# A change to a kernel

A Trainium2 kernel in Tile. Each change is traced through the code before it is run; then its result is given, and at the end why.

## The inputs

From the reference program:

~~~python
D_MODEL = 1024
BATCH = 1
SEQ = 512
DEPTH = 2
HEAD_DIM = 64
MIX_WIDTH = D_MODEL
N_HEADS_DIL = (MIX_WIDTH // 2) // HEAD_DIM
DIL_CONFIGS = ((128, 1), (512, 4), (2048, 16))
N_HEADS_MLA = (MIX_WIDTH // 2) // HEAD_DIM
MLA_NOPE = HEAD_DIM
MLA_ROPE = HEAD_DIM // 2
MLA_V = HEAD_DIM
Q_LORA = D_MODEL // 4
KV_LORA = D_MODEL // 8
D_FF = 4 * D_MODEL
ROPE_THETA = 10000.0
EPS = 1e-6
Q_BLOCK = 128
NEG_INF = -1e30
IN_SPLITS = (N_HEADS_DIL * HEAD_DIM, N_HEADS_DIL * HEAD_DIM, N_HEADS_DIL * HEAD_DIM, Q_LORA, KV_LORA, MLA_ROPE)
W_IN_COLS = sum(IN_SPLITS)
kernel_name = 'hybrid_dilated_mla_adaln_encoder'
_drawn_inputs = setup_inputs
def setup_inputs(seed: int = 0) -> dict:
    key = jax.random.key(seed)
    k = jax.random.split(key, 21)
    Ld = DEPTH
    f32 = jnp.float32
    def nrm(i, shape, fan_in, mult=1.0):
        return jax.random.normal(k[i], shape, f32) * (mult * fan_in ** -0.5)
    def gain(i, shape):
        return 1.0 + 0.02 * jax.random.normal(k[i], shape, f32)
    x = jax.random.normal(k[0], (BATCH, SEQ, D_MODEL), f32)
    c = jax.random.normal(k[1], (BATCH, D_MODEL), f32)
    offs = jax.random.randint(k[2], (BATCH, 1), 0, 1024, dtype=jnp.int32)
    positions = jnp.arange(SEQ, dtype=jnp.int32)[None, :] + offs
    return {
        'x': x,
        'c': c,
        'positions': positions,
        'w_mod': nrm(3, (Ld, D_MODEL, 6 * D_MODEL), D_MODEL, 0.5),
        'b_mod': 0.01 * jax.random.normal(k[4], (Ld, 6 * D_MODEL), f32),
        'g_norm_mix': gain(5, (Ld, D_MODEL)),
        'w_in': nrm(6, (Ld, D_MODEL, W_IN_COLS), D_MODEL),
        'g_q_dil': gain(7, (Ld, HEAD_DIM)),
        'g_k_dil': gain(8, (Ld, HEAD_DIM)),
        'g_cq': gain(9, (Ld, Q_LORA)),
        'w_q_up': nrm(10, (Ld, Q_LORA, N_HEADS_MLA * (MLA_NOPE + MLA_ROPE)), Q_LORA),
        'g_ckv': gain(11, (Ld, KV_LORA)),
        'w_kv_up': nrm(12, (Ld, KV_LORA, N_HEADS_MLA * (MLA_NOPE + MLA_V)), KV_LORA),
        'g_q_nope': gain(13, (Ld, MLA_NOPE)),
        'g_q_rope': gain(14, (Ld, MLA_ROPE)),
        'g_k_nope': gain(15, (Ld, MLA_NOPE)),
        'g_k_rope': gain(16, (Ld, MLA_ROPE)),
        'w_out': nrm(17, (Ld, MIX_WIDTH, D_MODEL), MIX_WIDTH),
        'g_norm_mlp': gain(18, (Ld, D_MODEL)),
        'w_mlp_in': nrm(19, (Ld, D_MODEL, D_FF), D_MODEL),
        'w_mlp_out': nrm(20, (Ld, D_FF, D_MODEL), D_FF),
    }
def setup_inputs(seed=0):
    import zlib
    import numpy as np
    out = dict(_drawn_inputs(seed))
    spreads = {}
    factors = {'g_norm_mix': 8.0,
     'g_q_dil': 8.0,
     'g_k_dil': 8.0,
     'g_cq': 8.0,
     'g_ckv': 8.0,
     'g_q_nope': 8.0,
     'g_q_rope': 8.0,
     'g_k_nope': 8.0,
     'g_k_rope': 8.0,
     'g_norm_mlp': 4.457}
    for name, (base, spread) in spreads.items():
        noise = np.random.default_rng([zlib.crc32(name.encode()), seed]).standard_normal(out[name].shape)
        drawn = base * np.exp(spread * noise) if base else spread * noise
        out[name] = jnp.asarray(drawn.astype(out[name].dtype))
    for name, factor in factors.items():
        out[name] = (out[name] * factor).astype(out[name].dtype)
    return out
~~~

## The kernel

This version passes the check below.

~~~python
import math
from contextlib import ExitStack
import numpy as np
import concourse.bass as bass
import concourse.tile as tile
from concourse import mybir
from concourse._compat import with_exitstack
F32 = mybir.dt.float32
F32R = mybir.dt.float32r
I32 = mybir.dt.int32
AF = mybir.ActivationFunctionType
OP = mybir.AluOpType
AX = mybir.AxisListType
L = 2
D = 1024
S = 512
H = 8
EPS = 1e-6
NQ, NR = 64, 32
W_C = 416
CFGS = ((128, 1), (512, 4), (2048, 16))
SLOPES = [2.0 ** (-8.0 * (h + 1) / H) for h in range(H)]
C_BMOD, C_GMIX, C_GMLP, C_GQD, C_GKD, C_GCQ, C_GCKV, C_GQN, C_GKN, N_COL = 0, 48, 56, 64, 65, 66, 68, 69, 70, 71
NRM = (('AAGG', 'GAGA'), ('GAGA', 'GAVG'))
TUNE = dict(
    F0=(0, 0), F1=(6.4, 2.33), T0=(3.23, 2.08), T1=(8.8, 8.8), M0=(0, 0), M1=(4, 4), M2=(4.1, 4.1),
    M3=(6.5, 6.55), LD0=(5, 5), LD1=(9, 9), LM=(6.45, 7.11), LO=(7.2, 7.2), OD0=(3.1, 3.1), OD1=(5.1, 5.1),
    OL0=(3.5, 3.5), OL1=(10.04, 10.04), MV0=(1.5,), MV1=(3.75,), MV2=(5.37,), MV3=(8,), MV4=(0.62,),
    MV5=(6.55,), MP0=(3.45,), MP1=(8.6,), W0=(13.54,), W1=(29.5,), W2=(33,),
)
@with_exitstack
def trunk(ctx: ExitStack, tc: tile.TileContext, a):
    nc = tc.nc
    tn = lambda k: TUNE[k][min(lay[0], len(TUNE[k]) - 1)]
    lay = [0]
    V, A, G, T, SY = nc.vector, nc.scalar, nc.gpsimd, nc.tensor, nc.sync
    const = ctx.enter_context(tc.tile_pool(name="const", bufs=1))
    pool = ctx.enter_context(tc.tile_pool(name="pool", bufs=1))
    psum = ctx.enter_context(tc.tile_pool(name="psum", bufs=1, space=bass.MemoryType.PSUM))
    dram = ctx.enter_context(tc.tile_pool(name="dram", bufs=1, space=bass.MemoryType.DRAM))
    uid = [0]
    def nm(p):
        uid[0] += 1
        return f"{p}{uid[0]}"
    BUFS = dict(h=8, qk=8, ot=8, pt=4, zz=2, raw=3, wh=4, wl=4, P=3, b=2, s=2, o=1, st=9, hs=9,
                mm=4, sc=2, tr=2)
    def t4(tag, shape, dt=F32R):
        return pool.tile(list(shape), dt, tag=tag, bufs=BUFS[tag], name=nm(tag))
    def s2(shape=(128, 512), dt=F32, tag="s"):
        return pool.tile(list(shape), dt, tag=tag, bufs=BUFS[tag], name=nm(tag))
    def small(n, tag="st"):
        return pool.tile([128, n], F32, tag=tag, bufs=BUFS[tag], name=nm(tag))
    def ps(tag, shape=(128, 512)):
        return psum.tile(list(shape), F32, tag=tag, bufs=BUFS[tag], name=nm(tag))
    def f(ap):
        return ap.bitcast(F32)
    def rot(i):
        return const.tile([128, 4, 2, 16], F32, tag=f"rot{i}", name=nm("rot"))
    def col(n, name):
        return const.tile([128, n], F32, name=nm(name))
    posc = const.tile([128, 4], I32, name="posc")
    inv = col(16, "inv")
    posr = s2([128, S], I32)
    A.dma_start(posc, a["pos"].rearrange("(t p) -> p t", p=128))
    A.dma_start(inv, bass.AP(tensor=a["inv"].tensor, offset=a["inv"].offset, ap=[[0, 128], [1, 16]]))
    A.dma_start(posr, bass.AP(tensor=a["pos"].tensor, offset=a["pos"].offset, ap=[[0, 128], [1, S]]))
    cs = col(8, "cs")
    SY.dma_start(cs, a["c"].rearrange("(k p) -> p k", p=128))
    ident = const.tile([128, 128], F32, name="ident")
    SY.dma_start(ident, a["ident"])
    xT = [const.tile([128, S], F32, name=f"x{j}") for j in range(8)]
    for j in range(8):
        SY.dma_start(xT[j], a["xT"][j])
    cols = [col(N_COL, f"cols{l}") for l in range(L)]
    SY.dma_start(cols[0], a["cols"][0])
    ones = const.tile([128, 128], F32, name="ones")
    V.memset(ones, 1.0)
    epsc = col(1, "eps")
    V.memset(epsc, EPS)
    def exp_tables():
        pre = A.preload_act_table_set("natural_log_exp_and_others")
        tc.keep_in_program_order(pre)
        ctx.enter_context(tc.issue_after(pre.ins))
    exp_tables()
    e = small(8)
    A.activation(e, cs, AF.Exp, scale=-1.0)
    V.tensor_scalar(e, e, 1.0, None, op0=OP.add)
    V.reciprocal(e, e)
    V.tensor_tensor(cs, cs, e, op=OP.mult)
    cb = const.tile([128, D], F32, name="cb")
    cbp = [ps("tr") for _ in range(2)]
    for i in range(2):
        dg = s2([128, 4, 128], tag="P")
        for k in range(4):
            V.tensor_scalar(dg[:, k], ident, cs[:, 4 * i + k:4 * i + k + 1], None, op0=OP.mult)
        T.matmul(cbp[i], ones, dg.rearrange("p k c -> p (k c)"), start=True, stop=True)
    sines = const.tile([128, 2, 4, 16], F32, name="sines")
    sin, cos = sines[:, 0], sines[:, 1]
    pf = col(4, "pf")
    def rotary():
        G.tensor_copy(pf, posc)
        ang, kf, w_ = sin, cos, s2([128, 4, 16])
        for t in range(4):
            G.tensor_scalar(ang[:, t], inv, pf[:, t:t + 1], 0.0, op0=OP.mult, op1=OP.add)
        G.tensor_scalar(kf, ang, 1.0 / (2 * math.pi), 12582912.0, op0=OP.mult, op1=OP.add)
        G.tensor_scalar(kf, kf, -12582912.0, 0.0, op0=OP.add, op1=OP.add)
        c1 = 6.28125
        c2 = float(np.float32(np.round((2 * math.pi - c1) * 2.0 ** 20) / 2.0 ** 20))
        c3 = 2 * math.pi - c1 - c2
        for cc in (c1, c2, c3):
            G.tensor_scalar(w_, kf, -cc, 0.0, op0=OP.mult, op1=OP.add)
            G.tensor_tensor(ang, ang, w_, op=OP.add)
        PI_ = 3.1415925
        G.tensor_scalar(ang, ang, PI_, -PI_, op0=OP.min, op1=OP.max)
        A.activation(kf, ang, AF.Abs)
        G.tensor_scalar(kf, kf, -1.0, math.pi / 2, op0=OP.mult, op1=OP.add)
    modc = [col(48, f"mod{l}") for l in range(L)]
    amix = [col(8, f"am{l}") for l in range(L)]
    amlp = [col(8, f"al{l}") for l in range(L)]
    def mod_load(l, i, tag):
        w = t4(tag, [128, D], F32)
        SY.dma_start(w, a["wmod"][l, i])
        return w
    def mod_block(l, i, tag="raw", pool_=False, pin=False):
        out = modc[l][:, i:i + 1]
        w = mod_load(l, i, tag)
        if pool_:
            G.tensor_tensor(w, w, cb, op=OP.mult)
            A.activation(w, w, AF.Copy, accum_out=out)
        else:
            r = V.scalar_tensor_tensor(w, w, 1.0, cb, op0=OP.mult, op1=OP.mult, accum_out=out)
            if pin:
                tc.keep_in_program_order(r)
    def mod_gate(l, second):
        i = 24 * second + 16
        V.tensor_tensor(modc[l][:, i:i + 8], modc[l][:, i:i + 8], cols[l][:, C_BMOD + i:C_BMOD + i + 8], op=OP.add)
    def mod_norm(l, second):
        b0 = 24 * second
        for i in (b0, b0 + 8):
            V.tensor_tensor(modc[l][:, i:i + 8], modc[l][:, i:i + 8], cols[l][:, C_BMOD + i:C_BMOD + i + 8], op=OP.add)
        g0 = C_GMLP if second else C_GMIX
        V.scalar_tensor_tensor((amlp if second else amix)[l], modc[l][:, b0 + 8:b0 + 16], 1.0,
                               cols[l][:, g0:g0 + 8], op0=OP.add, op1=OP.mult)
    gb0 = col(8, "gb0")
    V.scalar_tensor_tensor(gb0, cols[0][:, C_BMOD + 8:C_BMOD + 16], 1.0, cols[0][:, C_GMIX:C_GMIX + 8], op0=OP.add, op1=OP.mult)
    mraw = const.tile([128, 2, 16], F32, name="mraw")
    def first_norm(j):
        am, sh, t = amix[0][:, j:j + 1], modc[0][:, j:j + 1], small(2)
        gain = cols[0][:, C_GMIX + j:C_GMIX + j + 1]
        A.activation(t[:, 0:1], mraw[:, 0, 8 + j:9 + j], AF.Identity, bias=gb0[:, j:j + 1], scale=gain)
        A.activation(t[:, 1:2], mraw[:, 0, j:j + 1], AF.Identity, bias=cols[0][:, C_BMOD + j:C_BMOD + j + 1])
        A.activation(am, mraw[:, 1, 8 + j:9 + j], AF.Identity, bias=t[:, 0:1], scale=gain)
        A.activation(sh, mraw[:, 1, j:j + 1], AF.Identity, bias=t[:, 1:2])
    modq = []
    def queue_mod(l, second, gate):
        b0 = 24 * second + (16 if gate else 0)
        n = 8 if gate else 16
        for i in range(n):
            def fn(i=i, **kw):
                mod_block(l, b0 + i, **kw)
                if i == n - 1:
                    mod_gate(l, second) if gate else mod_norm(l, second)
            modq.append(fn)
    for l, second, gate in ((0, 0, 1), (0, 1, 0), (0, 1, 1), (1, 0, 0), (1, 0, 1), (1, 1, 0), (1, 1, 1)):
        queue_mod(l, second, gate)
    def next_mod(**kw):
        if modq:
            modq.pop(0)(**kw)
    def rsqrt_tiny(v, n, bank):
        y, t, r = bank[:, 512 - n:512], small(n), small(n)
        A.activation(t, v, AF.Ln, bias=epsc)
        A.activation(y, t, AF.Exp, scale=-0.5)
        V.scalar_tensor_tensor(t, v, EPS, y, op0=OP.add, op1=OP.mult)
        V.scalar_tensor_tensor(t, t, -0.5, y, op0=OP.mult, op1=OP.mult)
        V.scalar_tensor_tensor(r, t, 1.5, y, op0=OP.add, op1=OP.mult)
        return r
    def split(raw, n, tags=("wh", "wl"), keep=False):
        hi, lo = t4(tags[0], [128, 1024])[:, :n], t4(tags[1], [128, 1024])[:, :n]
        ra = A.activation(hi, raw, AF.Copy)
        rg = G.tensor_tensor(lo, raw, f(hi), op=OP.subtract)
        if keep:
            tc.keep_in_program_order(ra)
            tc.keep_in_program_order(rg)
        return hi, lo
    def load(src, n, raw="raw", keep=False):
        raw = t4(raw, [128, 1024], F32)[:, :n]
        r = SY.dma_start(raw, src)
        if keep:
            tc.keep_in_program_order(r)
        return raw
    def load_split(src, n, keep=False, tags=("wh", "wl")):
        return split(load(src, n, keep=keep), n, tags, keep=keep)
    def mm3(out, sh, sl, mh, ml, first, last):
        T.matmul(out, sh, mh, start=first, stop=False)
        T.matmul(out, sl, mh, start=False, stop=False)
        T.matmul(out, sh, ml, start=False, stop=last)
    HALF = [slice(0, 256), slice(256, 512)]
    def inv_rms(p, v, t):
        A.activation(t, p, AF.Ln, bias=epsc, scale=1.0 / D)
        V.tensor_scalar(v, p, 1.0 / D, EPS, op0=OP.mult, op1=OP.add)
        A.activation(p, t, AF.Exp, scale=-0.5)
        V.tensor_tensor(t, v, p, op=OP.mult)
        V.scalar_tensor_tensor(t, t, -0.5, p, op0=OP.mult, op1=OP.mult)
        V.scalar_tensor_tensor(p, t, 1.5, p, op0=OP.add, op1=OP.mult)
    def square_sum(acc, hf):
        part = ps("sc")[:, :256]
        A.activation(part, xT[0][:, hf], AF.Square)
        for j in range(1, 8):
            sq = s2([128, 256])
            A.activation(sq, xT[j][:, hf], AF.Square)
            V.tensor_tensor(acc if j == 7 else part, part, sq, op=OP.add)
    def norm_chunk(j, hf, y, A_, b_, hh, hl, on_pool):
        n = hf.stop - hf.start
        u = s2([128, n], tag="b") if on_pool else ps("sc")[:, :n]
        hi, lo = hh[j // 2][:, j % 2, hf], hl[j // 2][:, j % 2, hf]
        ga, be = A_[:, j:j + 1], b_[:, j:j + 1]
        if on_pool:
            V.tensor_tensor(u, xT[j][:, hf], y, op=OP.mult)
            A.activation(hi, u, AF.Identity, bias=be, scale=ga)
            G.tensor_scalar(u, u, ga, be, op0=OP.mult, op1=OP.add)
            G.tensor_tensor(lo, u, f(hi), op=OP.subtract)
        else:
            V.scalar_tensor_tensor(u, xT[j][:, hf], ga, y, op0=OP.mult, op1=OP.mult)
            A.activation(hi, u, AF.Identity, bias=be)
            V.scalar_tensor_tensor(lo, u, be, f(hi), op0=OP.add, op1=OP.subtract)
    def norm(hf, A_, b_, hh, hl):
        w = s2([128, 2, 256], tag="P")
        acc, v = s2([128, 256], tag="P"), w[:, 0]
        t = w[:, 1]
        square_sum(acc, hf)
        p = ps("tr")
        y, y0 = p[:, 0:256], p[:, 256:512]
        T.matmul(y, ones, acc, start=True, stop=True)
        V.tensor_scalar(v, y, 1.0 / D, EPS, op0=OP.mult, op1=OP.add)
        A.activation(t, v, AF.Ln)
        A.activation(y0, t, AF.Exp, scale=-0.5)
        V.tensor_tensor(t, v, y0, op=OP.mult)
        V.scalar_tensor_tensor(t, t, -0.5, y0, op0=OP.mult, op1=OP.mult)
        V.scalar_tensor_tensor(y, t, 1.5, y0, op0=OP.add, op1=OP.mult)
        for j in range(8):
            norm_chunk(j, hf, y, A_, b_, hh, hl, j % 2)
    def new_h():
        hh, hl = [], []
        for i in range(4):
            hh.append(t4("h", [128, 2, S]))
            hl.append(t4("h", [128, 2, S]))
        return hh, hl
    bias_d = [dram.tile([4, 128, S], F32, name=f"bias{h}") for h in range(8)]
    def positions():
        part = []
        for src, n, tile_ in ((posr, S, lambda dt: t4("ot", [128, 2, S], dt)),
                              (posc, 4, lambda dt: const.tile([128, 2, 4], dt, name=nm("pc")))):
            it = tile_(I32)
            V.tensor_scalar(it[:, 0], src, 16, None, op0=OP.arith_shift_right)
            V.tensor_scalar(it[:, 1], src, 65535, None, op0=OP.bitwise_and)
            ft = it.bitcast(F32) if n == S else tile_(F32)
            V.tensor_copy(ft, it)
            part.append(ft)
        row, clm = part
        V.tensor_scalar(clm[:, 0], clm[:, 0], -65536.0, None, op0=OP.mult)
        V.tensor_scalar(clm[:, 1], clm[:, 1], -1.0, None, op0=OP.mult)
        return row, clm
    def distances(row, clm):
        dist = [t4("ot", [128, 2, S], F32) for _ in range(2)]
        for qb in range(4):
            d, t = dist[qb // 2][:, qb % 2], s2()
            tc.keep_in_program_order(G.tensor_scalar(d, row[:, 0], 65536.0, clm[:, 0, qb:qb + 1], op0=OP.mult, op1=OP.add))
            G.tensor_scalar(t, row[:, 1], 1.0, clm[:, 1, qb:qb + 1], op0=OP.mult, op1=OP.add)
            G.tensor_tensor(d, d, t, op=OP.add)
        return dist
    def head(l, h, hd, score, bias, vals, o):
        pt = [(t4("pt", [128, 4, 256]), t4("pt", [128, 4, 256])) for _ in range(2)]
        for qb in range(4):
            sc = ps("sc")
            score(hd, sc, qb)
            m, l_, r_ = (small(1, "hs") for _ in range(3))
            P = s2(tag="P")
            if bias:
                b = s2(tag="b")
                if l == 0:
                    dist, g = bias
                    A.activation(b, dist[qb // 2][:, qb % 2], AF.Abs, scale=SLOPES[h])
                    G.tensor_tensor(b, b, g[:, 384 - 128 * qb:896 - 128 * qb], op=OP.add)
                    SY.dma_start(bias_d[h][qb], b)
                else:
                    SY.dma_start(b, bias_d[h][qb])
                V.tensor_tensor_reduce(P, sc, b, op0=OP.add, op1=OP.min, scale=1.0, scalar=3e38, accum_out=m)
                A.activation(P, P, AF.Exp, bias=m, scale=-1.0, accum_out=l_)
            else:
                V.tensor_reduce(m, sc, axis=AX.X, op=OP.max, negate=True)
                A.activation(P, sc, AF.Exp, bias=m, scale=1.0, accum_out=l_)
            V.reciprocal(r_, l_)
            e_ = NRM[l][bool(bias)][qb]
            if e_ == "A":
                A.activation(P, P, AF.Copy, scale=r_)
            elif e_ == "V":
                V.tensor_scalar(P, P, r_, None, op0=OP.mult)
            else:
                G.tensor_scalar(P, P, r_, 0.0, op0=OP.mult, op1=OP.add)
            tr = ps("tr", (128, 4, 128))
            for kc in range(4):
                T.transpose(tr[:, kc], P[:, kc * 128:(kc + 1) * 128], ident)
            c0 = (qb % 2) * 128
            hi, lo = (t[:, :, c0:c0 + 128] for t in pt[qb // 2])
            A.activation(hi, tr, AF.Copy)
            V.tensor_tensor(lo, tr, f(hi), op=OP.subtract)
            yield
        po = ps("tr")
        for qh in range(2):
            for kc in range(4):
                for w in range(2):
                    T.matmul(po[:, HALF[qh]], vals(hd, kc), pt[qh][w][:, kc], start=(kc == 0 and w == 0), stop=(kc == 3 and w == 1))
        r = slice(64 * hd, 64 * hd + 64)
        A.activation(o[r], po[64:128], AF.Copy)
        V.tensor_tensor(o[r], po[0:64], o[r], op=OP.add)
        yield
    hh, hl = new_h()
    bias0 = None
    for l in range(L):
        cl = cols[l]
        lay[0] = l
        def hx(t, k, c0, c1):
            return t[k // 2][:, k % 2, c0:c1]
        OT = []
        sm = (NQ + NR) ** -0.5
        kcol, mcol = col(1, "kcol"), col(1, "mcol")
        def gains():
            V.tensor_tensor(kcol, cl[:, C_GQD:C_GQD + 1], cl[:, C_GKD:C_GKD + 1], op=OP.mult)
            V.tensor_scalar(kcol, kcol, -(64.0 ** -0.5), None, op0=OP.mult)
            V.memset(mcol, sm)
            V.tensor_tensor(mcol[:64], cl[:64, C_GQN:C_GQN + 1], cl[:64, C_GKN:C_GKN + 1], op=OP.mult)
            V.tensor_scalar(mcol[:64], mcol[:64], sm, None, op0=OP.mult)
        def group(src, n):
            ws = {}
            def put(i, hi, lo):
                ws[i] = (hi.rearrange("p (k n) -> p k n", k=2), lo.rearrange("p (k n) -> p k n", k=2))
            def load(i, keep=False, tags=("wh", "wl")):
                put(i, *load_split(src[i], 2 * n, keep, tags))
            def step(bank, k, tb):
                mm3(bank, hx(hh, k, tb * 128, tb * 128 + 128), hx(hl, k, tb * 128, tb * 128 + 128),
                    ws[k // 2][0][:, k % 2], ws[k // 2][1][:, k % 2], k == 0, k == 7)
            return [lambda i=i, **kw: load(i, **kw) for i in range(4)], step, put
        def blocks(w, n, step, chain, tags=("mm",) * 4):
            for tb in range(4):
                st = {}
                def mm(k, tb=tb, st=st):
                    if k == 0:
                        st["b"] = ps(tags[tb])
                    step(st["b"][:, :n], k, tb)
                w["mm"].append([lambda k=k, mm=mm: mm(k) for k in range(8)])
                w["chain"].append(lambda tb=tb, st=st: chain(tb, st["b"]))
        def dil_prep(pr, k_outer=False):
            w = dict(mm=[], chain=[])
            w["load"], step, w["put"] = group(a["win"][l, pr], 384)
            R = {}
            def chain(tb, bank):
                half, t = tb // 2, tb % 2
                if tb == 0:
                    R["QS"], R["KH"], R["KL"] = (t4("qk", [128, 2, S]) for _ in range(3))
                    R["VD"] = t4("qk", [128, 4, 2, 2, 64])
                if t == 0:
                    R[half] = t4("pt" if pr == 0 else "zz", [128, 2, 4, 2, 64], F32)
                nb = 2 if l == 0 else 1
                if t == 0 or nb == 1:
                    R["sq"], R["bank"] = s2([128, 4 * nb, 64]), []
                sq, got = R["sq"], R["bank"]
                got.append((t, bank))
                A.activation(sq[:, 4 * len(got) - 4:4 * len(got)].rearrange("p h d -> p (h d)"), bank[:, 0:256],
                             AF.Square, scale=1.0 / 8)
                def values():
                    src = bank[:, 256:384].rearrange("p (h d) -> p h d", h=2)
                    vt = R["VD"][:, tb]
                    A.activation(vt[:, :, 0], src, AF.Copy)
                    V.tensor_tensor(vt[:, :, 1], src, f(vt[:, :, 0]), op=OP.subtract)
                if nb == 2:
                    values()
                if len(got) == nb:
                    v = small(4 * nb)
                    V.tensor_reduce(v, sq, axis=AX.X, op=OP.add)
                    rs = rsqrt_tiny(v, 4 * nb, bank)
                    for u, (t_, bk) in enumerate(got):
                        src = bk[:, 0:256].rearrange("p (h o d) -> p h o d", h=4, o=1).to_broadcast([128, 4, 2, 64])
                        scl = rs[:, 4 * u:4 * u + 4].rearrange("p (h o d) -> p h o d", o=1, d=1).to_broadcast([128, 4, 2, 64])
                        V.tensor_tensor(R[half][:, t_], src, scl, op=OP.mult)
                if nb == 1:
                    values()
            def tail(half):
                dq = R[half]
                for is_k in range(2):
                    tr = ps("mm", (128, 2, 2, 128))
                    for hd in range(2):
                        for t in range(2):
                            T.transpose(tr[:, hd, t], dq[:, t, 2 * is_k + hd].rearrange("p a b -> p (a b)"), ident)
                    src = tr.rearrange("p h t c -> p h (t c)")
                    if is_k:
                        kh, kl = R["KH"][:, :, HALF[half]], R["KL"][:, :, HALF[half]]
                        A.activation(kh, src, AF.Copy, scale=kcol)
                        V.scalar_tensor_tensor(kl, src, kcol, f(kh), op0=OP.mult, op1=OP.subtract)
                    else:
                        q = R["QS"][:, :, HALF[half]]
                        A.activation(q, src, AF.Copy)
                        V.tensor_tensor(q[64:128], src[64:128], f(q[64:128]), op=OP.subtract)
            def score(hd, sc, qb):
                q = R["QS"][:, hd, qb * 128:(qb + 1) * 128]
                T.matmul(sc, q, R["KH"][:, hd], start=True, stop=False)
                T.matmul(sc, q, R["KL"][:, hd], start=False, stop=True)
            w["score"], w["vals"] = score, lambda hd, kc: R["VD"][:, kc, hd].rearrange("p a b -> p (a b)")
            w["tail"] = [lambda half=half: tail(half) for half in range(2)]
            if k_outer:
                w["step"], w["do_chain"] = step, chain
            else:
                blocks(w, 384, step, chain, ("mm", "mm", "sc", "sc") if pr == 0 else ("mm",) * 4)
            return w
        def rope_tables(src, is_k):
            g = const.tile([128, NR], F32, tag="gr", name=nm("gr"))
            SY.dma_start(g, bass.AP(tensor=src.tensor, offset=src.offset, ap=[[0, 128], [1, NR]]))
            C = rot(2 * is_k)
            Sn = rot(2 * is_k + 1)
            ga = g[:, 0:16].rearrange("p (o d) -> p o d", o=1).to_broadcast([128, 4, 16])
            gb = g[:, 16:32].rearrange("p (o d) -> p o d", o=1).to_broadcast([128, 4, 16])
            tc.keep_in_program_order(G.tensor_tensor(C[:, :, 0], cos, ga, op=OP.mult))
            G.tensor_tensor(C[:, :, 1], cos, gb, op=OP.mult)
            G.tensor_tensor(Sn[:, :, 0], sin, gb, op=OP.mult)
            G.tensor_scalar(Sn[:, :, 0], Sn[:, :, 0], -1.0, 0.0, op0=OP.mult, op1=OP.add)
            G.tensor_tensor(Sn[:, :, 1], sin, ga, op=OP.mult)
            return C, Sn
        lat = {}
        def latent():
            w = dict(mm=[], chain=[])
            w["load"], step, w["put"] = group(a["winc"][l], W_C)
            def chain(tb, bank):
                if tb == 0:
                    lat["kr"] = const.tile([128, 4, NR], F32, tag="kr", name=nm("kr"))
                    lat["cn"] = [t4("zz", [128, 2, 384], F32) for _ in range(2)]
                kr, cn = lat["kr"], lat["cn"][tb // 2][:, tb % 2]
                sq = s2()
                v = small(3)
                for i, (c0, c1_) in enumerate(((0, 256), (256, 384), (384, 416))):
                    A.activation(sq[:, c0:c1_], bank[:, c0:c1_], AF.Square, scale=(c1_ - c0) ** -0.5, accum_out=v[:, i:i + 1])
                rs = rsqrt_tiny(v, 3, bank)
                V.tensor_scalar(cn[:, 0:256], bank[:, 0:256], rs[:, 0:1], None, op0=OP.mult)
                V.tensor_scalar(cn[:, 256:384], bank[:, 256:384], rs[:, 1:2], None, op0=OP.mult)
                V.tensor_scalar(kr[:, tb], bank[:, 384:416], rs[:, 2:3], None, op0=OP.mult)
            blocks(w, W_C, step, chain)
            w["step"], w["do_chain"] = step, chain
            def tail():
                cn = lat["cn"]
                lat["CT"] = []
                for i in range(3):
                    tr = ps("mm", (128, 4, 128))
                    for tb in range(4):
                        T.transpose(tr[:, tb], cn[tb // 2][:, tb % 2, i * 128:(i + 1) * 128], ident)
                    ct = t4("ot", [128, 2, S])
                    src = tr.rearrange("p t c -> p (t c)")
                    g = cl[:, C_GCQ + i:C_GCQ + i + 1]
                    A.activation(ct[:, 0], src, AF.Copy, scale=g)
                    V.scalar_tensor_tensor(ct[:, 1], src, g, f(ct[:, 0]), op0=OP.mult, op1=OP.subtract)
                    lat["CT"].append(ct)
            def rope():
                lat["Cq"], lat["Sq"] = rope_tables(a["gqr"][l], 0)
                Ck, Sk = rope_tables(a["gkr"][l], 1)
                krot = lat["krot"] = rot(4)
                kv_ = lat["kr"].rearrange("p t (a d) -> p t a d", a=2)
                t1 = s2([128, 4, 2, 16])
                G.tensor_tensor(krot, kv_, Ck, op=OP.mult)
                G.tensor_tensor(t1[:, :, 0], kv_[:, :, 1], Sk[:, :, 0], op=OP.mult)
                G.tensor_tensor(t1[:, :, 1], kv_[:, :, 0], Sk[:, :, 1], op=OP.mult)
                G.tensor_tensor(krot, krot, t1, op=OP.add)
            w["tail"], w["rope"] = tail, rope
            return w
        def mla_prep(pr):
            R = {}
            def load():
                R["w"] = load_split(a["wup"][l, pr], 640)
            def mm(tb):
                CT, (wh, wl) = lat["CT"], R["w"]
                tk = slice(tb * 128, tb * 128 + 128)
                bk = R[tb] = ps("mm")
                mm3(bk[:, 0:256], CT[2][:, 0, tk], CT[2][:, 1, tk], wh[:, 384:640], wl[:, 384:640], True, True)
                for k in range(2):
                    mm3(bk[:, 256:448], CT[k][:, 0, tk], CT[k][:, 1, tk], wh[:, k * 192:(k + 1) * 192],
                        wl[:, k * 192:(k + 1) * 192], k == 0, k == 1)
            def chain(tb):
                Cq, Sq, krot = lat["Cq"], lat["Sq"], lat["krot"]
                half, t = tb // 2, tb % 2
                if tb == 0:
                    R["QH"], R["QL"], R["MH"], R["ML"] = (t4(("h", "qk")[pr % 2], [128, 2, S]) for _ in range(4))
                    R["VM"] = t4("qk", [128, 4, 2, 2, 64])
                bk = R[tb]
                if t == 0:
                    R["sq"] = s2([128, 2, 4, 64])
                    R["sr"] = const.tile([128, 2, 2, 32], F32, tag="sr", name=nm("sr"))
                    R["n", half] = t4("zz", [128, 2, 4, 96], F32)
                sq, sr = R["sq"], R["sr"]
                A.activation(sq[:, t].rearrange("p h d -> p (h d)"), bk[:, 128:384], AF.Square, scale=NQ ** -0.5)
                A.activation(sr[:, t].rearrange("p h d -> p (h d)"), bk[:, 384:448], AF.Square, scale=NR ** -0.5)
                src = bk[:, 0:128].rearrange("p (h d) -> p h d", h=2)
                vt = R["VM"][:, tb]
                A.activation(vt[:, :, 0], src, AF.Copy)
                V.tensor_tensor(vt[:, :, 1], src, f(vt[:, :, 0]), op=OP.subtract)
                if t == 0:
                    return
                v = small(12)
                V.tensor_reduce(v[:, 0:8], sq.rearrange("p t h d -> p (t h) d"), axis=AX.X, op=OP.add)
                V.tensor_reduce(v[:, 8:12], sr.rearrange("p t h d -> p (t h) d"), axis=AX.X, op=OP.add)
                rs = rsqrt_tiny(v, 12, bk)
                n9 = R["n", half]
                xr = s2([128, 2, 2, 2, 32])
                for u in range(2):
                    bu = R[tb - 1 + u]
                    V.tensor_tensor(xr[:, 0, u], bu[:, 384:448].rearrange("p (h d) -> p h d", h=2),
                                    rs[:, 8 + 2 * u:10 + 2 * u].rearrange("p (h o) -> p h o", o=1).to_broadcast([128, 2, 32]), op=OP.mult)
                    V.tensor_tensor(n9[:, u, :, 0:64], bu[:, 128:384].rearrange("p (h d) -> p h d", h=4),
                                    rs[:, 4 * u:4 * u + 4].rearrange("p (h o) -> p h o", o=1).to_broadcast([128, 4, 64]), op=OP.mult)
                x0 = xr[:, 0].rearrange("p t h (a d) -> p t h a d", a=2)
                x1 = xr[:, 1].rearrange("p t h (a d) -> p t h a d", a=2)
                two = slice(tb - 1, tb + 1)
                def tb4(t_):
                    return t_.rearrange("p t (o d) -> p t o d", o=1).to_broadcast([128, 2, 2, 16])
                for i in range(2):
                    G.tensor_tensor(x1[:, :, :, i], x0[:, :, :, 1 - i], tb4(Sq[:, two, i]), op=OP.mult)
                for i in range(2):
                    G.tensor_tensor(x0[:, :, :, i], x0[:, :, :, i], tb4(Cq[:, two, i]), op=OP.mult)
                G.tensor_tensor(n9[:, :, 2:4, 64:96], xr[:, 0], xr[:, 1], op=OP.add)
                G.tensor_copy(n9[:, :, 0:2, 64:96],
                              krot[:, two].rearrange("p t (o a) d -> p t o (a d)", o=1).to_broadcast([128, 2, 2, 32]))
            def tail(half):
                n96 = R["n", half]
                for is_k in range(2):
                    tr = ps("mm", (128, 2, 2, 128))
                    for hd in range(2):
                        for t in range(2):
                            T.transpose(tr[:96, hd, t], n96[:, t, (0 if is_k else 2) + hd], ident)
                    src = tr.rearrange("p h t c -> p h (t c)")[:96]
                    dh, dl = (R["MH"], R["ML"]) if is_k else (R["QH"], R["QL"])
                    dh, dl = dh[:96, :, HALF[half]], dl[:96, :, HALF[half]]
                    if is_k:
                        A.activation(dh, src, AF.Copy, scale=mcol[:96])
                        V.scalar_tensor_tensor(dl, src, mcol[:96], f(dh), op0=OP.mult, op1=OP.subtract)
                    else:
                        A.activation(dh, src, AF.Copy)
                        V.tensor_tensor(dl, src, f(dh), op=OP.subtract)
            def score(hd, sc, qb):
                qs = slice(qb * 128, (qb + 1) * 128)
                mm3(sc, R["QH"][:96, hd, qs], R["QL"][:96, hd, qs], R["MH"][:96, hd], R["ML"][:96, hd], True, True)
            return dict(load=[load], mm=[[lambda tb=tb: mm(tb)] for tb in range(4)],
                        chain=[lambda tb=tb: chain(tb) for tb in range(4)], tail=[lambda h=h: tail(h) for h in range(2)],
                        score=score, vals=lambda hd, kc: R["VM"][:, kc, hd].rearrange("p a b -> p (a b)"))
        def heads(st, w):
            pr, bias = st % 4, (bias0 if l == 0 else True) if st < 4 else None
            o = s2(tag="o")
            for hd in range(2):
                yield from head(l, 2 * pr + hd, hd, w["score"], bias, w["vals"], o)
            ot = t4("h" if st in (2, 3) else "ot", [128, 2, S])
            A.activation(ot[:, 0], o, AF.Copy)
            G.tensor_tensor(ot[:, 1], o, f(ot[:, 0]), op=OP.subtract)
            OT.append(ot)
        gt1 = modc[l][:, 16:24]
        def add_x(j, hf, p, gt):
            V.scalar_tensor_tensor(xT[j][:, hf], p, gt[:, j:j + 1], xT[j][:, hf], op0=OP.mult, op1=OP.add)
        wo = {}
        def out_load(half, jj):
            hi, lo = load_split(a["wout"][l, half, jj], 1024, tags=("zz", "zz") if half and jj == 3 else ("wh", "wl"))
            wo[half, jj] = (hi.rearrange("p (j k m) -> p j k m", j=2, k=4), lo.rearrange("p (j k m) -> p j k m", j=2, k=4))
        def out_dil(j):
            wh, wl = wo[0, j // 2]
            p = ps("mm")
            for k in range(4):
                mm3(p, wh[:, j % 2, k], wl[:, j % 2, k], OT[k][:, 0], OT[k][:, 1], k == 0, k == 3)
            add_x(j, slice(0, S), p, gt1)
        def run(events):
            for _, fn in sorted(events, key=lambda x: x[0]):
                fn()
        def weave(main, events):
            ev = sorted(events, key=lambda x: x[0])
            i = 0
            for _ in main:
                i += 1
                while ev and ev[0][0] < i:
                    ev.pop(0)[1]()
            for _, fn in ev:
                fn()
        def spread(fns, p0, p1):
            return [(p0 + (p1 - p0) * i / max(1, len(fns) - 1), fn) for i, fn in enumerate(fns)]
        def flow(w, p0, p1):
            d = (p1 - p0) / 4
            ev = []
            for tb in range(4):
                b0 = p0 + d * tb
                ev += spread(w["mm"][tb], b0, b0 + 0.9 * d) + [(b0 + 0.95 * d, w["chain"][tb])]
            return ev
        PR = {i: dil_prep(i, l == 0 and i == 0) for i in range(4)}
        PR.update({4 + i: mla_prep(i) for i in range(4)})
        W = latent()
        if l == 0:
            p = ps("sc")
            v, t = s2(tag="b"), s2(tag="b")
            us = [t4("pt", [128, 2, S], F32) for _ in range(4)]
            ml, wr = {}, {}
            def mods(k):
                ml[8 + k] = mod_load(0, 8 + k, "qk")
                ml[k] = mod_load(0, k, "qk")
            def weights(i):
                raw = ("raw", "zz")[i % 2]
                wr[i] = load(a["win"][0, 0, i], 768, raw), load(a["winc"][0, i], 2 * W_C, raw)
            def splits(i):
                PR[0]["put"](i, *split(wr[i][0], 768))
                W["put"](i, *split(wr[i][1], 2 * W_C, ("ot", "ot") if i < 2 else ("wh", "wl")))
            def mod_mul(i):
                for w in range(2):
                    c = slice(512 * w, 512 * w + 512)
                    V.scalar_tensor_tensor(ml[i][:, c], ml[i][:, c], 1.0, cbp[w], op0=OP.mult, op1=OP.mult,
                                           accum_out=mraw[:, w, i:i + 1])
            E = mybir.EngineType
            with tc.manual_schedule(engines={E.SP, E.DVE, E.Activation, E.Pool}):
                for k in range(8):
                    mods(k)
                    if k % 2 == 0:
                        weights(k // 2)
                rotary()
                sq0, sqp = s2(tag="o"), ps("mm")
                A.activation(sqp, xT[0], AF.Square)
                for j in range(1, 8):
                    sq = s2(tag="P")
                    A.activation(sq, xT[j], AF.Square)
                    V.tensor_tensor(sq0 if j == 7 else sqp, sqp, sq, op=OP.add)
                T.matmul(p, ones, sq0, start=True, stop=True)
                banks = [ps("mm") for _ in range(4)]
                lbanks = [ps("sc")]
                A.activation(sines, sines, AF.Sin)
                exp_tables()
                row, clm = positions()
                splits(0)
                mod_mul(8)
                mod_mul(0)
                inv_rms(p, v, t)
                for k in range(8):
                    u = us[k // 2][:, k % 2]
                    hi, lo = hh[k // 2][:, k % 2], hl[k // 2][:, k % 2]
                    ga, be = amix[0][:, k:k + 1], modc[0][:, k:k + 1]
                    V.tensor_tensor(u, xT[k], p, op=OP.mult)
                    first_norm(k)
                    A.activation(hi, u, AF.Identity, bias=be, scale=ga)
                    A.activation(u, u, AF.Identity, bias=be, scale=ga)
                    G.tensor_tensor(lo, u, f(hi), op=OP.subtract)
                    if k % 2 == 0 and k < 6:
                        splits(k // 2 + 1)
                    if k < 7:
                        mod_mul(9 + k)
                        mod_mul(k + 1)
                    for tb in range(4):
                        PR[0]["step"](banks[tb][:, :384], k, tb)
                    W["step"](lbanks[0][:, :W_C], k, 0)
            gains()
            g = t4("ot", [128, 896], F32)
            tc.keep_in_program_order(SY.dma_start(g, a["lnc"]))
            lbanks.append(ps("sc"))
            for k in range(8):
                W["step"](lbanks[1][:, :W_C], k, 1)
            for tb in range(4):
                PR[0]["do_chain"](tb, banks[tb])
            bias0 = distances(row, clm), g
            for fn in PR[1]["load"][:2]:
                fn(keep=True)
            for tb in (2, 3):
                lbanks.append(ps("mm"))
                for k in range(8):
                    W["step"](lbanks[tb][:, :W_C], k, tb)
            for i in range(2):
                tc.keep_in_program_order(A.activation(cb[:, 512 * i:512 * i + 512], cbp[i], AF.Copy))
            for fn in PR[0]["tail"]:
                fn()
            for tb in range(4):
                W["do_chain"](tb, lbanks[tb])
            W["tail"]()
            for l2 in range(1, L):
                SY.dma_start(cols[l2], a["cols"][l2])
        else:
            gains()
            for fn in PR[0]["load"]:
                fn()
            for i in range(4):
                W["load"][i](tags=("pt", "pt") if i == 3 else ("ot", "ot"))
            ev = []
            for n, (w, tb) in enumerate(((PR[0], 0), (PR[0], 1), (W, 0), (W, 1), (PR[0], 2), (PR[0], 3), (W, 2), (W, 3))):
                ev += spread(w["mm"][tb], 4 * n, 4 * n + 3.6) + [(4 * n + 3.8, w["chain"][tb])]
            run(ev + [(tn("W0"), PR[0]["tail"][0]), (tn("W1"), PR[0]["tail"][1]), (tn("W2"), W["tail"]), (tn("W2"), W["rope"])])
        for st in range(8):
            ev = []
            nx = PR.get(st + 1)
            if st == 0:
                if l == 0:
                    ev += spread(PR[1]["load"][2:], -2, -1)
                else:
                    ev += spread(PR[1]["load"], -2, -1)
            if st < 3:
                ev += flow(nx, tn("F0"), tn("F1")) + [(tn("T0"), nx["tail"][0]), (tn("T1"), nx["tail"][1])]
            elif nx:
                ev += flow(nx, tn("M0"), tn("M1")) + [(tn("M2"), nx["tail"][0]), (tn("M3"), nx["tail"][1])]
            if st < 2:
                ev += spread(PR[st + 2]["load"], tn("LD0"), tn("LD1"))
            elif st < 6:
                ev += [(tn("LM"), PR[st + 2]["load"][0])]
            if st >= 3 and st < 7:
                ev += [(tn("LO"), lambda jj=st - 3: out_load(0, jj))]
            if st >= 4:
                ev += [(tn("OD0"), lambda j=2 * (st - 4): out_dil(j)), (tn("OD1"), lambda j=2 * (st - 4) + 1: out_dil(j))]
            if st == 7:
                ev += spread([lambda jj=jj: out_load(1, jj) for jj in range(4)], tn("OL0"), tn("OL1"))
            if l == 0 and st == 1:
                ev += [(2, W["rope"])]
            if l == 0:
                on_dve = ("MV0", "MV1", "MV2", "MV3") if st < 3 else ("MV4", "MV5") if 4 <= st < 7 else ()
                on_pool = ("MP0", "MP1") if 4 <= st < 7 else ()
                ev += [(tn(x), lambda: next_mod(pin=True)) for x in on_dve]
                ev += [(tn(x), lambda: next_mod(pool_=True)) for x in on_pool]
            weave(heads(st, PR[st]), ev)
        h2h, h2l = new_h()
        def out_lat(j, p, hf, ks, first, last):
            wh, wl = wo[1, j // 2]
            for k in ks:
                mm3(p, wh[:, j % 2, k], wl[:, j % 2, k], OT[4 + k][:, 0, hf], OT[4 + k][:, 1, hf],
                    first and k == ks[0], last and k == ks[-1])
        hf, held = HALF[0], {}
        for j in (4, 5, 6, 7, 0, 1, 2, 3):
            p = ps("mm")[:, :256]
            out_lat(j, p, hf, (0, 1, 2), True, j >= 4)
            if j >= 4:
                add_x(j, hf, p, gt1)
            else:
                held[j] = p
        for j in range(8):
            p = held[j] if j < 4 else ps("mm")[:, :256]
            out_lat(j, p, hf, (3,), j >= 4, True)
            add_x(j, hf, p, gt1)
        norm(hf, amlp[l], modc[l][:, 24:32], h2h, h2l)
        hf = HALF[1]
        for j in range(8):
            p = ps("mm")[:, :256]
            out_lat(j, p, hf, (0, 1, 2, 3), True, True)
            add_x(j, hf, p, gt1)
        norm(hf, amlp[l], modc[l][:, 24:32], h2h, h2l)
        gt2 = modc[l][:, 40:48]
        if l + 1 < L:
            hh, hl = new_h()
        def mlp1_post(p, hf, r2):
            n = hf.stop - hf.start
            r = s2([128, n], tag="P")
            A.activation(r, p, AF.Relu)
            V.scalar_tensor_tensor(p, p, 0.0, r, op0=OP.max, op1=OP.mult)
            A.activation(r2[:, 0, hf], r, AF.Square)
            V.tensor_tensor(r2[:, 1, hf], p, f(r2[:, 0, hf]), op=OP.subtract)
        def w1_tile(i):
            tags = ("wh", "wl") if i >= 4 else ("pt", "pt") if i < 2 else ("qk", "qk")
            return tuple(t.rearrange("p (k m) -> p k m", k=8) for t in load_split(a["w1"][l, i], 1024, tags=tags))
        R2 = {}
        def mlp1(i, hf, w):
            n = hf.stop - hf.start
            p = ps("mm")[:, :n]
            for k in range(8):
                mm3(p, w[0][:, k], w[1][:, k], hx(h2h, k, hf.start, hf.stop), hx(h2l, k, hf.start, hf.stop), k == 0, k == 7)
            mlp1_post(p, hf, R2[i])
        FULL = slice(0, S)
        for grp in ((0, 8), (8, 16), (16, 24), (24, 28), (28, 32)):
            rng = range(*grp)
            ws = [w1_tile(i) for i in range(8)] if grp[0] == 0 else []
            for i in rng:
                R2[i] = t4(("qk", "ot")[i % 2], [128, 2, S])
            rest = rng
            if grp[0] == 0:
                for hf in HALF:
                    for i in range(8):
                        mlp1(i, hf, ws[i])
                        if l == 0 and hf.start and i:
                            next_mod(tag="pt", pin=True)
                            if i == 7:
                                next_mod(tag="pt", pin=True)
                rest = ()
            for i in rest:
                mlp1(i, FULL, w1_tile(i))
                if l == 0:
                    next_mod(tag="pt", pin=True)
                    next_mod(tag="pt", pin=True)
            if grp[1] - grp[0] == 8:
                for j in range(8):
                    w = tuple(t.rearrange("p (k m) -> p k m", k=8) for t in load_split(a["w2a"][l, grp[0] // 8, j], 1024))
                    p = ps("mm")
                    for k in range(8):
                        r2 = R2[grp[0] + k]
                        mm3(p, w[0][:, k], w[1][:, k], r2[:, 0], r2[:, 1], k == 0, k == 7)
                    add_x(j, FULL, p, gt2)
            else:
                gi = (grp[0] - 24) // 4
                ws = []
                for hf in ((FULL,) if gi == 0 else HALF):
                    n = hf.stop - hf.start
                    for j in range(8):
                        if j % 2 == 0 and len(ws) < 4:
                            ws.append(tuple(t.rearrange("p (j k m) -> p j k m", j=2, k=4)
                                            for t in load_split(a["w2b"][l, gi, j // 2], 1024)))
                        w = ws[j // 2]
                        p = ps("mm")[:, :n]
                        for k in range(4):
                            r2 = R2[grp[0] + k]
                            mm3(p, w[0][:, j % 2, k], w[1][:, j % 2, k], r2[:, 0, hf], r2[:, 1, hf], k == 0, k == 3)
                        add_x(j, hf, p, gt2)
                        if gi == 1 and l == L - 1:
                            SY.dma_start(a["out"][j][:, hf], xT[j][:, hf])
                    if gi == 1 and l + 1 < L:
                        norm(hf, amix[l + 1], modc[l + 1][:, 0:8], hh, hl)
def _layout(i):
    g = {k: np.ascontiguousarray(np.asarray(v)) for k, v in i.items()}
    ct = np.ascontiguousarray
    f32 = np.float32
    r = {}
    r["xT"] = ct(g["x"][0].T).reshape(8, 128, S)
    r["c"] = g["c"][0]
    r["pos"] = g["positions"][0]
    r["wmod"] = ct(g["w_mod"].transpose(0, 2, 1)).reshape(L, 48, 128, D)
    def cols(v):
        return v.reshape(L, -1, 128).transpose(0, 2, 1)
    def pad(v):
        return np.concatenate([v, np.zeros((L, 128 - v.shape[1]), f32)], 1)[:, :, None]
    def twice(v):
        return np.concatenate([v, v], 1)[:, :, None]
    r["cols"] = ct(np.concatenate([
        cols(g["b_mod"]), cols(g["g_norm_mix"]), cols(g["g_norm_mlp"]), twice(g["g_q_dil"]), twice(g["g_k_dil"]),
        cols(g["g_cq"]), cols(g["g_ckv"]), pad(g["g_q_nope"]), pad(g["g_k_nope"])], 2))
    w = g["w_in"].reshape(L, 4, 2, 128, -1)
    r["win"] = ct(w[..., :1536].reshape(L, 4, 2, 128, 3, 4, 128).transpose(0, 5, 1, 3, 2, 4, 6)).reshape(L, 4, 4, 128, 768)
    r["winc"] = ct(w[..., 1536:].transpose(0, 1, 3, 2, 4)).reshape(L, 4, 128, 2 * W_C)
    q = g["w_q_up"].reshape(L, 2, 128, 4, 2, 96)
    q = np.concatenate([q[..., :64].reshape(L, 2, 128, 4, 128), q[..., 64:].reshape(L, 2, 128, 4, 64)], -1)
    kv = g["w_kv_up"].reshape(L, 128, 4, 2, 128)
    kv = np.concatenate([kv[..., 64:].reshape(L, 128, 4, 128), kv[..., :64].reshape(L, 128, 4, 128)], -1)
    r["wup"] = ct(np.concatenate([q.transpose(0, 3, 2, 1, 4).reshape(L, 4, 128, 384), kv.transpose(0, 2, 1, 3)], -1))
    r["gqr"], r["gkr"] = g["g_q_rope"], g["g_k_rope"]
    r["wout"] = ct(g["w_out"].reshape(L, 2, 4, 128, 4, 2, 128).transpose(0, 1, 4, 3, 5, 2, 6)).reshape(L, 2, 4, 128, 1024)
    r["w1"] = ct(g["w_mlp_in"].reshape(L, 8, 128, 32, 128).transpose(0, 3, 2, 1, 4)).reshape(L, 32, 128, 1024)
    w2 = g["w_mlp_out"]
    r["w2a"] = ct(w2[:, :3072].reshape(L, 3, 8, 128, 8, 128).transpose(0, 1, 4, 3, 2, 5)).reshape(L, 3, 8, 128, 1024)
    r["w2b"] = ct(w2[:, 3072:].reshape(L, 2, 4, 128, 4, 2, 128).transpose(0, 1, 4, 3, 5, 2, 6)).reshape(L, 2, 4, 128, 1024)
    r["ident"] = np.eye(128, dtype=f32)
    rel = np.abs(np.arange(896)[None, :] - 384 - np.arange(128)[:, None])
    n = sum(((rel % d == 0) & (rel // d <= wd // (2 * d))).astype(int) for wd, d in CFGS)
    r["lnc"] = np.where(n > 0, -np.log(np.maximum(n, 1)), 1e30).astype(f32)
    r["inv"] = (np.float32(10000.0) ** (-np.arange(16, dtype=f32) / np.float32(16))).astype(f32)
    return r
def kernel(**inputs):
    import concourse.bacc as bacc
    from concourse.bass_utils import run_bass_kernel_spmd
    nc = bacc.Bacc("TRN2", target_bir_lowering=False, num_devices=1)
    arrays, aps = {}, {}
    for name, v in _layout(inputs).items():
        arrays[f"in_{name}_dram"] = v
        aps[name] = nc.dram_tensor(f"in_{name}_dram", v.shape, mybir.dt.from_np(v.dtype), kind="ExternalInput").ap()
    aps["out"] = nc.dram_tensor("out_0_dram", (8, 128, S), F32, kind="ExternalOutput").ap()
    with tile.TileContext(nc, schedule_with_timeline_sim=True) as tc:
        trunk(tc, aps)
    r = run_bass_kernel_spmd(nc, [arrays], core_ids=[0])
    return np.ascontiguousarray(r.results[0]["out_0_dram"].reshape(D, S).T)[None]
~~~

## The check

Each version is built for the chip and then run in the instruction-level simulator with its race detector on. The run must end, and the outputs must be finite and agree with the reference within bounds. A version can fail by a data race, a semaphore race, a deadlock, NaN or inf, wrong values, a read of memory that it has not written, or a refusal by the build. The simulator fills memory that was never written with NaN and refuses most reads of bytes that still belong to an earlier tile. Tile gives a tile its slot at its first write; tiles of one tag take their slots in the order in which the code first writes them, while other ready work may be reordered; a deadlock over slots is found when the kernel is built. The race detector takes semaphore waits and drains, with what follows from them, as order. Queue order serves between TensorE's matmuls and transposes, except in the row-tile case below; on another engine it does not order a compute instruction's write after an earlier compute instruction's read, whatever the distance. It also counts as data races, when nothing orders them, two engines on one PSUM bank and 32-partition quadrant, reads included; two matmuls from different row tiles of one tiling mode into one bank and quadrant; and two Pool instructions in which different Q7 cores both read or both write the same 16 partitions, the cores being counted from each operand's start partition. A wait on an engine's compute instruction covers its earlier compute instructions. Most reads of SBUF or PSUM bytes last written under another tensor's name are refused, padding included.

## Change 1, to the kernel above

~~~diff
--- before.py
+++ after.py
@@ -617,6 +617,9 @@
                     mods(k)
                     if k % 2 == 0:
                         weights(k // 2)
+                g = t4("ot", [128, 896], F32)
+                SY.dma_start(g, a["lnc"])
+                wr1 = [load(a["win"][0, 1, i], 768) for i in range(2)]
                 rotary()
                 sq0, sqp = s2(tag="o"), ps("mm")
                 A.activation(sqp, xT[0], AF.Square)
@@ -652,16 +655,14 @@
                         PR[0]["step"](banks[tb][:, :384], k, tb)
                     W["step"](lbanks[0][:, :W_C], k, 0)
             gains()
-            g = t4("ot", [128, 896], F32)
-            tc.keep_in_program_order(SY.dma_start(g, a["lnc"]))
             lbanks.append(ps("sc"))
             for k in range(8):
                 W["step"](lbanks[1][:, :W_C], k, 1)
             for tb in range(4):
                 PR[0]["do_chain"](tb, banks[tb])
             bias0 = distances(row, clm), g
-            for fn in PR[1]["load"][:2]:
-                fn(keep=True)
+            for i in range(2):
+                PR[1]["put"](i, *split(wr1[i], 768))
             for tb in (2, 3):
                 lbanks.append(ps("mm"))
                 for k in range(8):
~~~

### Trace

1. The diff, in order.
 - Hunk 1, inside `tc.manual_schedule(engines={E.SP, E.DVE, E.Activation, E.Pool})`, after the `mods`/`weights` loop: adds `g` (tag `ot`, 8 slots, 896 fp32) with its SP DMA, and two `load(a["win"][0, 1, i], 768)` (tag `raw`, 3 slots).
 - Hunk 2, after `gains()`: removes the old `g` tile and its kept DMA.
 - Same hunk: `PR[1]["load"][:2]` with `keep=True` becomes `put(i, *split(wr1[i], 768))`, with no keep.

2. Data of the new operands. `a["lnc"]` is [128, 896] and `g` is [128, 896]. `a["win"][0, 1, i]` is [128, 768], which equals `src[i]` for PR[1] with n = 384. `put` stores `ws[0]` and `ws[1]`, and stage 0 still runs `PR[1]["load"][2:]` for 2 and 3. Names and shapes agree; this closes.

3. Tag `raw`. The first writes in code order are wr[0] (2 tiles), wr[2] (2 tiles), then wr1 (2 tiles). Tile 4 needs a release by `splits(0)`. Tiles 5 and 6 need further releases by `splits(0)` and `splits(2)`. No SP instruction stands between wr1 and the end of the manual block, so wr1 alone blocks nothing there. Its readers are the two later `split` calls. By itself this closes.

4. Tag `wh`/`wl`. Tiles 1 to 6 are PR0-0, PR0-1, PR0-2, W-2, PR0-3, W-3; PR1's pair is 7 and 8. With 4 slots, tiles 7 and 8 need PR0-2 and PR0-3 released, which happens after k = 5 and k = 7 of the `PR[0]["step"]` matmuls. Losing `keep` changes only placement, because the data dependencies remain. This closes.

5. Tag `ot`, as a count. Before the change: row, W-0 hi/lo, W-1 hi/lo, g, dist x2 = 8. After it: g, row, the four W tiles, dist x2 = 8. The peak is unchanged, so capacity closes. The order has changed, though: `g` was sixth and is now first, ahead of `it = tile_(I32)` in `positions()`.

6. Can `g` be written first? SP is in the manual block, so its DMA follows `mods(0)` to `mods(7)` and `weights(0)` to `weights(3)`. Each `mods(k)` takes two `qk` tiles: `ml[8+k]` and `ml[k]`. k = 0..3 fill all 8 slots. k = 4 loads ml[12], the ninth, which needs a slot released. The only readers of these tiles are the `V.scalar_tensor_tensor` lines of `mod_mul`, the first being `mod_mul(8)`.

7. Where is `mod_mul(8)` on DVE? The block's order is the square-sum adds, then `row, clm = positions()`, then `splits(0)`, then `mod_mul(8)`. DVE is manual too, so `mod_mul(8)` follows `V.tensor_scalar(it[:, 0], src, 16, ...)`, which is the first write of `row`, the second `ot` tile.

8. Following the circle:
 - The first write of `row` must come after the first write of `g`, since tiles of one tag are first written in code order.
 - The DMA of `g` is behind `mods(4)` on SP.
 - `mods(4)` needs a `qk` slot from `mod_mul(8)`.
 - `mod_mul(8)` is behind `positions()` on DVE.
 - `positions()` begins with the write of `row`.
 The cycle has no exit. Having 8 free `ot` slots does not help, since the constraint is tag order and not space.

9. Is there a second circle by `raw`? `weights(2)` runs at k = 4, after `mods(4)`, and its second tile needs `splits(0)`. That split writes `W["put"]`'s `ot` tiles on ACT and Pool, again later in `ot` order than `g`. SP would therefore be stuck here as well, even with more `qk` slots.

10. Did the old order escape it? There `row` was the first `ot` tile and did not wait on any SP load of the manual block; the DMA of `posr` is on the ACT queue before the block. `positions()` then ran, `mod_mul(8)` freed ml[8], and `mods(4)` went on. `g` came after the block, behind every `mods`. The move of `g` makes the cycle.

11. Remaining places. `distances` reads row and clm as before. Later `G.tensor_tensor(b, b, g[...])` reads a `g` fully written by one DMA. No new PSUM access exists, and no engine rule is touched, since plain fp32 DMA from SP is allowed.

12. Weighing. The cycle of steps 6 to 8 is certain on every schedule, because both SP and DVE are pinned to program order; step 9 repeats it by another path. No race or wrong value is reached before it. The forecast is a deadlock over slots, found while the kernel is built.

Verdict before the run: it deadlocks (chance of passing: 4 in 100).

### Result

The version deadlocked.

~~~text
DeadlockException: Deadlock detected!
Tile qk49_182 (needed by I-183, InstDMACopy from kernel.py::122) is waiting for a slot of tag 'qk' of pool 'pool' (bufs=8); all of that tag's slots are held by qk37_158, qk38_160, qk41_166, qk42_168, qk43_170, qk44_172, qk47_178, qk48_180.
Tile gr312_1369 (needed by I-1370, InstDMACopy from kernel.py::416) is waiting for a slot of tag 'gr' of pool 'const' (bufs=1); all of that tag's slots are held by gr309_1360.
If the tiles on a line above must be live at the same time, raise bufs= for their tag or give some of them another tag.
  line 859, in kernel: with tile.TileContext(nc, schedule_with_timeline_sim=True) as tc:
~~~

## Trying a fix

Steps 6 to 8: `qk49_182`, needed by I-183, is the ninth `qk` tile, `ml[12]`, with `bufs=8` slots held. The `gr312_1369` line, held by `gr309_1360`, is likely fallout. A repair that moves only `g`, and keeps it in tag `ot` and its DMA behind the `mods` loop on SP, must place `g` after `row` and the four W tiles in `ot` order, still inside the block.

~~~diff
--- before.py
+++ after.py
@@ -618,6 +618,4 @@
                     if k % 2 == 0:
                         weights(k // 2)
-                g = t4("ot", [128, 896], F32)
-                SY.dma_start(g, a["lnc"])
                 wr1 = [load(a["win"][0, 1, i], 768) for i in range(2)]
                 rotary()
@@ -655,4 +653,6 @@
                         PR[0]["step"](banks[tb][:, :384], k, tb)
                     W["step"](lbanks[0][:, :W_C], k, 0)
+                g = t4("ot", [128, 896], F32)
+                SY.dma_start(g, a["lnc"])
             gains()
             lbanks.append(ps("sc"))
~~~

`row` no longer waits for SP, so `mod_mul(8)` can free `ml[8]`. `g` is again sixth of eight `ot` tiles, and its DMA follows `wr1` on SP. The second `wr1` tile needs `splits(2)`, which needs neither `g` nor `wr1`, so that wait closes. Space is unchanged. The remaining risk is the placement of the PR[1] splits, now without `keep`, and slot waits that the first deadlock hid; their data dependencies remain. Chance of passing: 85 in 100.

The patched version passed the check.

The run confirms that the slot deadlock is gone, and the `gr` line with it; the patched version was not run on a chip. The patch cures the fault for the check. The try's "must" is too strong about "still inside the block": the kernel before the change writes `g` after the block and passes. Both `wr1` loads keep their moved place, and `g` stays inside the block. Given up is the issue of `g` right after the `mods` loop: on SP it now stands behind the `wr1` loads, the second of which waits for `splits(2)`.

## Why change 1 failed

The rule that decides the case is Tile's: tiles of one tag are first written in the order in which the code writes them, free slots or not. Before the change, `row` was the first `ot` tile and the DMA of `g` came after the block. The first write of `row` on DVE therefore did not wait for an SP load that itself needed a `mod_mul` to free a slot.

On a chip. The build stops while the instructions are being ordered, so no program exists and nothing reaches a chip.

The trace in hindsight. The forecast of a deadlock was right. Steps 6 to 8 decided it.

Step 9 is false: "That split writes `W["put"]`'s `ot` tiles", so "SP would therefore be stuck here as well". The fourth `raw` tile needs only the first `raw` tile, which `PR[0]["put"]` releases by writing `wh`/`wl`, before any `ot` tile. The second circle runs through `zz`: `weights(3)` needs `splits(1)`, which stands behind the `ot` copy of `splits(0)` on ACT (not run alone). Step 12's "step 9 repeats it by another path" falls with it as argued. The patched version lacks the `zz` circle too, since `g` follows the four W tiles there.

To carry over. When a tile's first write is moved ahead of others of its tag, list the tag's other first writes that now follow it. Then check whether anything the moved write waits for, the slot releases that its own queue needs included, stands behind one of those, by pinned engine order or by data.
